# A change to a kernel

A Trainium2 kernel in raw Bass. Each change is traced through the code before it is run; then its result is given, and at the end why.

## The inputs

From the reference program:

~~~python
D_MODEL = 1024
BATCH = 1
SEQ = 256
DEPTH = 2
MLA_HEADS = 8
MLA_NOPE = 64
MLA_ROPE = 32
MLA_V = 64
Q_LORA = 384
KV_LORA = 256
ROPE_BASE = 10000.0
DSA_HEADS = 8
DSA_DIM = 64
IDX_HEADS = 8
IDX_DIM = 32
TOPK_MAX = 256
D_MIX = MLA_HEADS * MLA_V + DSA_HEADS * DSA_DIM
N_EXPERTS = 16
N_GROUPS = 4
EXPERTS_PER_GROUP = N_EXPERTS // N_GROUPS
TOP_K_EXPERTS = 2
GROUP_SCORE_K = 2
D_FF_EXPERT = 512
ALPHA = (2.0 * DEPTH) ** 0.25
BETA = (8.0 * DEPTH) ** -0.25
Q_BLOCK = 128
LN_EPS = 1e-5
RMS_EPS = 1e-6
SPLIT_SIZES = (Q_LORA, KV_LORA, MLA_ROPE, DSA_HEADS * DSA_DIM, DSA_DIM, DSA_DIM,
               IDX_HEADS * IDX_DIM, IDX_DIM, IDX_HEADS)
SPLIT_POINTS = tuple(int(v) for v in np.cumsum(SPLIT_SIZES)[:-1])
IN_COLS = int(sum(SPLIT_SIZES))
DSA_V_START = int(sum(SPLIT_SIZES[:5]))
CTX_LEN = 256
GRID_W = 64
N_EVEN = (DEPTH + 1) // 2
N_ODD = DEPTH // 2
DEEPNORM_ALPHA = (2.0 * DEPTH) ** 0.25
DEEPNORM_BETA = (8.0 * DEPTH) ** -0.25
N_MOD = 9
D_FF = 2816
def setup_inputs(seed=0):
    out = dict(first_inputs(seed))
    for name, value in second_inputs(seed + 1).items():
        if name != "x":
            out[name + "_2"] = value
    return out
def setup_inputs(seed=0):
    import zlib
    import numpy as np
    out = dict(_drawn_inputs(seed))
    spreads = {}
    factors = {'q_norm_g': 8.0,
     'kv_norm_g': 8.0,
     'router_bias': 4.081,
     'ctx_2': 7.544,
     'c_ctx_2': 3.819,
     'ada_b_2': 6.797,
     'gdn_a_log_2': 8.0,
     'gdn_dt_bias_2': 3.738,
     'gdn_out_norm_2': 33.965,
     'cf_dw_bias_2': 8.0,
     'cf_ln_g_2': 34.213,
     'cf_ln_b_2': 32.575,
     'attn_q_norm_2': 24.559,
     'attn_k_norm_2': 29.685}
    for name, (base, spread) in spreads.items():
        noise = np.random.default_rng([zlib.crc32(name.encode()), seed]).standard_normal(out[name].shape)
        drawn = base * np.exp(spread * noise) if base else spread * noise
        out[name] = __import__('jax').numpy.asarray(drawn.astype(out[name].dtype))
    for name, factor in factors.items():
        out[name] = (out[name] * factor).astype(out[name].dtype)
    return out
~~~

## The kernel

This version passes the check below. Parts that the changes do not touch are left out, as marked.

~~~python
from contextlib import ExitStack
import numpy as np
import concourse.bass as bass
from concourse import mybir
F32 = mybir.dt.float32
F32R = mybir.dt.float32r
ALU = mybir.AluOpType
ACT = mybir.ActivationFunctionType
AXX = mybir.AxisListType.X
P = 128
D = 1024
DC = D // P
T = 256
TT = T // P
# ... lines 15 to 22 left out
E_N, E_F = 16, 512
MOE_CH = E_N * E_F // P
DFF = 2816
FF_CH = DFF // P
GH, GD = 4, 128
GCONV, CCONV = 5, 31
CCH = 4
AH, AKV, AD = 8, 2, 128
# ... lines 31 to 39 left out
HALVES = 4
GROUPS, PER_GROUP = 4, 4
BIG_CHUNKS = PER_GROUP * E_F // P
PAIRS = BIG_CHUNKS // 2
RANK_SLOTS = (P, 88, 64)
RANK_AT = (0, P, P + 88)
SPLIT_SLOTS = P + 88
# ... lines 47 to 52 stand in the diff
ACT_ORDER1 = "E0 P0 B0 E1 P1 B1 E2 P2 B2 E3 P3 B3".split()
DVE_ORDER1 = "h1 a1 A0 b1 N0 A1 c1 O0 N1 A2 O1 N2 A3 O2 N3 O3".split()
MOD_IN_ATTEND = {"Q1": 4, "T3": 2}
# ... lines 56 to 62 left out
    table, at = {}, 0
# ... lines 64 to 69 left out
COLS, NCOLS = columns([(f"{n}{layer}", c) for layer in range(DEPTH) for n, c in PER_LAYER] + [
    ("cond", 2 * DC), ("gconv", 12 * GCONV), ("cconv", CCH * CCONV), ("cbias", CCH), ("clng", CCH), ("clnb", CCH),
    ("qn", 1), ("kn", 1), ("rbias", E_N), ("alog", 2 * GH), ("dtb", 2 * GH), ("outn", GD), ("rw", DC * E_N), ("ln_eps", 1), ("rms_eps", 1)])
CONS, NCONS = columns([
    ("ident", P), ("mean_of", P), ("part_of", 32), ("perm32", P), ("permA", P), ("cos32", T), ("sin32", T), ("cosA", T), ("sinA", T),
    ("causal", TT * T), ("dist", TT * T), ("first4", 4), ("first16", E_N), ("count4", 4), ("rank_base", 4), ("pick", 23), ("tri0", P), ("tri1", P),
    ("lvl0", LEVELS * P), ("lvl1", LEVELS * P), ("fold", 2)])
class Stage:
    def __init__(self, name, base, marks):
        self.name, self.base, self.u0, self.split_units = name, dict(base), None, None
        self.names, self.total, self.seen = {}, {}, {"pe": 0, "act": 0, "dve": 0}
        for eng in ("pe", "act", "dve"):
            m = marks.get(eng, [])
            self.names[eng] = {} if isinstance(m, int) else {n: i + 1 for i, n in enumerate(m)}
# ... lines 84 to 86 left out
    def v(self, eng, name):
        return self.base[eng] + (name if isinstance(name, int) else self.names[eng][name])
    def one(self, eng, name):
        self.seen[eng] += 1
        assert self.names[eng][name] == self.seen[eng], (self.name, eng, name, self.seen[eng])
        return 1
# ... lines 93 to 107 left out
def build(nc, w, out):
    with ExitStack() as ctx:
        def sb(name, shape):
            return ctx.enter_context(nc.sbuf_tensor(name, shape, F32))
        def sem(name):
            return ctx.enter_context(nc.semaphore(name))
# ... lines 114 to 116 left out
        X = sb("X", [P, DC, N2])
# ... lines 118 to 124 left out
        def part(memory, name, shape, dt=F32R):
            return memory.enter_context(nc.sbuf_tensor(name, shape, dt))
        with ExitStack() as both_:
            w_hi, w_lo = part(both_, "w_hi", [P, HALVES, D]), part(both_, "w_lo", [P, HALVES, D])
            with ExitStack() as one:
                x_hi, x_lo = part(one, "x_hi", [P, DC, N2]), part(one, "x_lo", [P, DC, N2])
                h_hi, h_lo = part(one, "h_hi", [P, FF_SEGS[0], N2]), part(one, "h_lo", [P, FF_SEGS[0], N2])
            with ExitStack() as other:
# ... lines 133 to 139 stand in the diff
        ps = ctx.enter_context(nc.psum_tensor("ps", [P, 8, 512], F32))
        pe_done, act_done, dve_done = sem("pe_done"), sem("act_done"), sem("dve_done")
        act_step, dve_step = sem("act_step"), sem("dve_step")
# ... lines 143 to 150 left out
        xin_done, xhi_done, xlo_done = sem("xin_done"), sem("xhi_done"), sem("xlo_done")
# ... lines 152 to 159 left out
        group_ids = ctx.enter_context(nc.sbuf_tensor("group_ids", [P, GROUPS], mybir.dt.int32))
# ... lines 161 to 167 left out
        router_w = cols[:, COLS["rw"][0]:COLS["rw"][0] + DC * E_N].rearrange("p (k e) -> p k e", k=DC)
# ... lines 169 to 171 left out
        kept_at = {name: i for i, name in enumerate(FOLDED)}
        FED = {of[4]: name for name, of in FOLDED.items() if of[4]}
        ones = con("pick", 11, 1).broadcast_to([P, P])
        class Space:
            def __init__(self, at=0, end=AREA, base=area):
                self.at, self.end, self.base = at, end, base
            def take(self, *shape):
                n = int(np.prod(shape))
                v = self.base[:, self.at:self.at + n]
                self.at += n
                assert self.at <= self.end, self.at
                names = "abcd"[:len(shape)]
                if len(shape) > 1:
                    v = v.rearrange(f"p ({' '.join(names)}) -> p {' '.join(names)}", **dict(zip(names, shape)))
# ... lines 186 to 196 stand in the diff
        QA, KVA, DQ, IQ, KR = s.take(QC, T), s.take(KVC, T), s.take(4, T), s.take(2, T), s.take(T)
        IK, DK, KN = s.take(T), s.take(T), s.take(4, T)
        DV, V = s.take(TT, VD), s.take(TT, H * VD)
        IW, QN, QR = s.take(TT, H), s.take(4, T), s.take(2, T)
        S1, PT1 = [s.take(2048), s.take(2048)], [s.take(16, P), s.take(16, P)]
        SC, SB, top8 = s.take(TT, 2, T), s.take(TT, H, T), s.take(8)
        RB1, mx1, inv1 = s.take(2, 4, P), s.take(H), s.take(H)
        RT = HM[:, :, T:N2]
        OT1 = HM[:, :, 0:T]
        s = Space()
        CI = s.take(12, 2, T + GCONV - 1)
        QKV = s.take(12, N2)
        pair_at = s.at
        GL, VAL = s.take(CCH, 2, T + CCONV - 1), s.take(CCH, N2)
        pair_end = s.at
        SGt = tmp
        Zr, AB, Gg, Bb = s.take(4, 512), s.take(4, 16), s.take(4, 8), s.take(4, 8)
        St, CF = s.take(2, GH * P), s.take(CCH, N2)
        gp = s.take(4, 40)
# ... lines 216 to 218 left out
        s = Space()
        rowK, rowV, OR = s.take(4, GH, P), s.take(4, GH, P), s.take(4, GH, P)
        assert s.at <= 12 * 2 * (T + GCONV - 1)
        big = [Y[:].rearrange("p a b -> p (a b)"), HM[:].rearrange("p a b -> p (a b)")]
        half = (pair_end - pair_at) // 2
        def per_direction(d):
            a, b = Space(0, 4096, big[d]), Space(pair_at + d * half, pair_at + (d + 1) * half)
            names = ("gB", "bB", "DEC", "MT", "AT", "XT", "Xi", "R")
            got = {n: a.take(GH, P) for n in names}
            got.update({n: b.take(GH, P) for n in ("Yv", "QS", "ET0", "ET1")})
            got["VB"] = Space(tail_at + d * 544).take(GH, P)
            got["sm"] = Space(tail_at + d * 544 + 512).take(32)
            return got
        DN = [per_direction(0), per_direction(1)]
        s = Space()
        AQ, AK, SQq, SQk = s.take(AH, T), s.take(AKV, N2), s.take(AH, T), s.take(AKV, N2)
        AV, S2, PT2 = s.take(4, AKV * AD), [s.take(2048), s.take(2048)], [s.take(16, P), s.take(16, P)]
        RB2, mx2, inv2 = s.take(2, 4, P), s.take(4), s.take(4)
        OT2 = HM[:, :, 0:T]
        now = {"pe": 0, "act": 0, "dve": 0}
        stages, streams, unit_count = {}, [], [0]
        def stage(name, **marks):
# ... lines 241 to 243 left out
            stages[name] = st
            return st
        def stream(st, tensor, n, first, step, width=UNIT, split=False):
# ... lines 247 to 250 left out
            for c in range(n):
                streams.append((lambda picked, c=c: tensor[c], width, lo_done if split else pe_done, first + c * step))
# ... lines 253 to 262 left out
        MOE_UNITS, RAW_DONE = [("A", 0, 0), ("B", 0, 0)], {}
        for p_ in range(PAIRS):
            if p_:
                MOE_UNITS.append(("D", 0, p_ - 1))
            MOE_UNITS += [("A", 0, p_ + 1), ("B", 0, p_ + 1)] if p_ < PAIRS - 1 else [("D", 0, p_)]
# ... lines 268 to 270 left out
            MOE_UNITS += third_units
        for p_ in range(2 * PAIRS + 2):
            if p_ < 2 * PAIRS:
# ... lines 274 to 279 stand in the diff
            st = stage(name)
            st.layer, st.u0 = l, unit_count[0]
            st.h0, st.c0, st.b0, st.f0, st.r0, st.s0, st.y0 = [count[k] for k in "hcbfusy"]
            tensors = {"A": w["moe_up"][l][0], "B": w["moe_up"][l][1], "D": w["moe_down"][l]}
            for key in MOE_UNITS:
                kind, rank, p_ = key
                def source(picked, kind=kind, rank=rank, p_=p_):
                    return tensors[kind][picked[rank] * PAIRS + p_]
                done = (raw_used, st.r0 + RAW_DONE[key]) if rank == 3 else (lo_done, st.h0 + HALF_AT[key] + 2)
                streams.append((source, UNIT, *done))
            unit_count[0] += len(MOE_UNITS)
            order_at[st.u0] = st
            st.split_units = [i for i, u in enumerate(MOE_UNITS) if u[1] < 3]
            st.unit_at = {u: st.u0 + i for i, u in enumerate(MOE_UNITS)}
# ... lines 294 to 299 left out
            count["y"] += len(RANK_SLOTS)
        order_at = {}
        def ffn_stage(name, segments, wu, wd, n, modulated=None):
            st = stage(name)
            st.segments, st.modulated = segments, modulated
            st.h0, st.c0, st.b0, st.x0, st.k0 = count["h"], count["c"], count["b"], count["x"], count["k"]
# ... lines 306 to 314 left out
            count.update(h=h, c=st.c0 + c, b=st.b0 + DC * len(segments), x=st.x0 + DC, k=st.k0 + (0 if name in FED else DC))
        sites, site_banks, mod_unit_at, sessions = {}, {}, [], []
        def modulation_site(key, n, banks, first_in=None):
# ... lines 318 to 321 left out
            for q in range(q0, q0 + n):
                mod_unit_at.append(unit_count[0])
                streams.append((lambda picked, q=q: w["ada"][q // MOD_UNITS][q % MOD_UNITS], UNIT, mod_product, q + 1))
                unit_count[0] += 1
        for l in range(DEPTH):
# ... lines 327 to 339 left out
                modulation_site(n + u, m, (6, 7))
            out_stage(n + "out", w["w_o"][l])
            ln_stage(n + "ln1", True)
# ... lines 343 to 349 stand in the diff
            moe_stage(n + "moe", l)
            ln_stage(n + "ln2")
            modulation_site(n + "ln2", 2, (4, 5), n + "ln2")
        for l in range(DEPTH):
# ... lines 354 to 359 left out
            if l == 0:
                order = [f"c{c}" for c in range(20)]
                st = stage(n + "in", pe=order + ["ab", "z"], act=order + ["ab"] + [f"silu{c}" for c in range(12)] + ["z"],
# ... lines 363 to 372 left out
                for i in range(4):
                    both = lambda *names: [f"{x}.{d}" for x in names for d in range(2)]
                    lv = both("Y0") + [x for j in range(1, LEVELS) for x in both(f"Y{j}", f"Z{j}")]
                    stage(f"{n}scan{i}", pe=both("A", "B") + lv + both("V", "O"),
                          act=both("exp") + both("qs") + both(*[f"Y{j}" for j in range(1, LEVELS)]) + both("vn"),
                          dve=both("inp") + both("dec") + both("mt") + both("at") + both(*[f"X{j}" for j in range(LEVELS)]))
# ... lines 379 to 381 left out
            else:
                order = [f"q{c}" for c in range(AH)] + [f"k{c}" for c in range(AKV)] + ["v"]
                st = stage(n + "in", pe=order, act=order)
# ... lines 385 to 394 left out
        assert len(mod_unit_at) == DEPTH * MOD_UNITS, len(mod_unit_at)
        def enter(eng, name):
            st = stages[name]
            if st.base["pe"]:
                eng.wait_ge(pe_done, st.base["pe"])
                eng.wait_ge(act_done, st.base["act"])
                eng.wait_ge(dve_done, st.base["dve"])
            return st
        def fl(ap):
            return ap.rearrange("p h k -> p (h k)")
        def fill_ring(sp):
            picked = None
            for u, (source, width, done, value) in enumerate(streams):
                if u in order_at:
                    n = f"b1.{order_at[u].layer}.router"
# ... lines 410 to 416 stand in the diff
        def unit_here(pe, u, i=None):
            value = 16 * (u // SLOTS + 1)
            pe.wait_ge(arrived[u % SLOTS], value if i is None else value + 16 * i)
            return ring[:, u % SLOTS, :]
        def dot(pe, dst, pairs, count=None):
            for n, (a, b) in enumerate(pairs):
                ins = pe.matmul(dst, a, b, start=(n == 0), stop=(n == (count or len(pairs)) - 1))
            return ins
# ... lines 425 to 428 left out
        def split_hi(act, st, j, i):
# ... lines 430 to 436 left out
            act.activation(w_hi[:, j % HALVES, :], ring[:, u % SLOTS, (j % 2) * D:(j % 2 + 1) * D], ACT.Copy)\
               .then_inc(hi_done, 1)
        def split_lo(dve, st, j, i):
# ... lines 440 to 442 left out
            dve.tensor_tensor(w_lo[:, j % HALVES, :], ring[:, u % SLOTS, (j % 2) * D:(j % 2 + 1) * D],
                              w_hi[:, j % HALVES, :].bitcast(F32), ALU.subtract).then_inc(lo_done, 1)
        def split_first(eng, split, follows, first=0, last=HALVES):
            if follows:
                for j in range(first, last):
                    split(eng, stages[follows], j, None)
        def ffn_pe(pe, name, n, xh, xl, hh, hl):
            st = stages[name] if name in FED else enter(pe, name)
# ... lines 451 to 463 left out
            def up_first():
                pairs = [half(e, None) for e in range(2)]
                for k in range(DC):
                    pe.wait_ge(xlo_done, st.x0 + k + 1)
                    for e, (hi, lo) in enumerate(pairs):
# ... lines 469 to 472 left out
            def down(j, f, i, hidden, last):
                hi, lo = half(j, i)
                for at, d in enumerate((4, 5, 6, 7, 0, 1, 2, 3) if hidden else range(DC)):
# ... lines 476 to 483 left out
            for seg, m in enumerate(st.segments):
# ... lines 485 to 507 left out
        def steps(eng, count, body, turn, first=0):
            for s_ in range(first):
                body(s_, None)
            turns = (count - first) // turn
            if turns:
                with eng.Fori(0, turns) as i:
                    for s_ in range(turn):
                        body(first + s_, i)
            for s_ in range(first + turns * turn, count):
                body(s_, None)
        def ffn_act(act, name, l, n, src, xh):
# ... lines 519 to 521 left out
            def second_half(k):
                shift, scale = st.modulated
                act.activation(Y[:, k, T:N2], X[:, k, T:N2], ACT.Identity, scale=MD[:, l, scale, k, 1:2],
# ... lines 525 to 532 left out
            for k in range(DC if name not in FED else 0):
# ... lines 534 to 539 left out
                act.activation(xh[:, k, 0:n], src[:, k, 0:n], ACT.Copy).then_inc(xhi_done, 1)
# ... lines 541 to 557 left out
        def ffn_dve(dve, link, name, l, n, src, xh, xl, hh, hl, gate):
            st = enter(dve, name)
            total = 3 * sum(st.segments)
            split = lambda j, i: split_lo(dve, st, j, i)
            def low(k):
                dve.wait_ge(xhi_done, st.x0 + k + 1)
                dve.wait_ge(xin_done, st.k0 + k + 1)
                dve.tensor_tensor(xl[:, k, 0:n], src[:, k, 0:n], xh[:, k, 0:n].bitcast(F32), ALU.subtract).then_inc(xlo_done, 1)
# ... lines 566 to 568 left out
            else:
                shift, scale = st.modulated
                for k in range(DC):
                    dve.tensor_scalar(Y[:, k, 0:T], X[:, k, 0:T], MD[:, l, scale, k, 0:1], MD[:, l, shift, k, 0:1], ALU.mult, ALU.add)\
# ... lines 573 to 576 left out
                dve.wait_ge(xlo_done, st.x0 + DC)
# ... lines 578 to 581 left out
            for seg, m in enumerate(st.segments):
                links = 2
                def chunk(s_, i):
# ... lines 585 to 596 left out
                    dve.tensor_tensor(hl[:, f, 0:n], t, hh[:, f, 0:n].bitcast(F32), ALU.subtract).then_inc(hid_done, 1)
# ... lines 598 to 640 left out
        def out_pe(pe, name, src, n):
# ... lines 642 to 644 left out
            for d in range(DC):
                wt = unit_here(pe, st.u0 + d // 2)
                o = (d % 2) * D
                dot(pe, ps[:, d, 0:n], [(wt[:, o + k * P:o + (k + 1) * P], src(k)) for k in range(DC)]).then_inc(pe_done, 1)
# ... lines 649 to 681 left out
        def ln_act(act, link, name, n, g, b, follows=None):
# ... lines 683 to 688 left out
            act.activation(row[:, 1, 0:n], ps[:, 1, 0:n], ACT.Copy).then_inc(act_done, st.one("act", "squares"))
# ... lines 690 to 703 left out
        def ln_dve(dve, link, name, n, follows=None):
# ... lines 705 to 736 left out
        def folded_act(act, name, n):
# ... lines 738 to 740 left out
            for k in range(DC):
# ... lines 742 to 745 left out
                ins.then_inc(xhi_done if feeds else hm_done, 1)
        def folded_dve(dve, name, n):
# ... lines 748 to 750 left out
            def low(k):
                dve.wait_ge(xhi_done, stages[feeds].x0 + k + 1)
# ... lines 753 to 755 left out
                ins.then_inc(xlo_done, 1)
# ... lines 757 to 769 left out
        def keep_x_act(act, name, n):
            g, b = [f"ln{x}{name[-1]}{name[3]}" for x in "gb"]
            for k in range(DC):
                act.wait_ge(y_scaled, DC * kept_at[name] + k + 1)
                act.activation(X[:, k, 0:n], Y[:, k, 0:n], ACT.Identity, scale=col(g, k), bias=col(b, k)).then_inc(x_kept, 1)
# ... lines 775 to 875 left out
        def in1_pe(pe, n):
            st = enter(pe, n)
            for c in range(14):
# ... lines 879 to 882 left out
                dot(pe, ps[:, c % 8, 0:T], [(wt[:, o + k * P:o + (k + 1) * P], X[:, k, 0:T]) for k in range(DC)])\
# ... lines 884 to 886 left out
            for t in range(TT):
                ins = dot(pe, ps[:, 6 + t, 0:72], [(X[:, k, t * P:(t + 1) * P], wt[:, k * 72:(k + 1) * 72]) for k in range(DC)])
            ins.then_inc(pe_done, st.one("pe", "rows"))
            pe.drain().then_inc(pe_done, 1)
        def copy_marked(act, st, bank, pairs, mark):
            act.wait_ge(pe_done, st.v("pe", mark))
            for dst, src in pairs:
                ins = act.activation(dst, src, ACT.Copy)
            ins.then_inc(act_done, st.one("act", mark))
        def in1_act(act, n):
# ... lines 897 to 899 left out
            for c, dst in enumerate(plain):
                copy_marked(act, st, c % 8, [(dst, ps[:, c % 8, 0:T])], f"c{c}")
            act.wait_ge(pe_done, st.v("pe", "rows"))
            for t in range(TT):
                act.activation(IW[:, t, :], ps[:, 6 + t, 0:H], ACT.Copy, scale=H ** -0.5)
                ins = act.activation(DV[:, t, :], ps[:, 6 + t, H:H + VD], ACT.Copy)
            ins.then_inc(act_done, st.one("act", "rows"))
            act.drain().then_inc(act_done, 1)
        def rms1_pe(pe, n):
# ... lines 909 to 911 left out
            dot(pe, ps[:, 0, 0:T], [(mean_of, HM[:, k, 0:T]) for k in range(QC)])
            dot(pe, ps[:, 1, 0:T], [(mean_of, HM[:, QC + k, 0:T]) for k in range(KVC)]).then_inc(pe_done, st.one("pe", "sums"))
# ... lines 914 to 934 left out
        def up1_pe(pe, n):
            st = enter(pe, n)
            modulation_kept(pe, n[:-2] + "rms")
            for c in range(6):
                wt = unit_here(pe, st.u0 + c // 3)
                o = (c % 3) * QC * P
                dot(pe, ps[:, c, 0:T], [(wt[:, o + k * P:o + (k + 1) * P], QA[:, k, :]) for k in range(QC)])\
                    .then_inc(pe_done, st.one("pe", f"c{c}"))
            wt = unit_here(pe, st.u0 + 2)
            for c in range(6, 10):
# ... lines 945 to 947 left out
                dot(pe, ps[:, c % 8, 0:T], [(wt[:, o + k * P:o + (k + 1) * P], KVA[:, k, :]) for k in range(KVC)])\
                    .then_inc(pe_done, st.one("pe", f"c{c}"))
            pe.wait_ge(act_done, st.v("act", "c3"))
            for t in range(TT):
                ins = dot(pe, ps[:, 2 + t, :], [(KVA[:, k, t * P:(t + 1) * P], wt[:, 1024 + k * 512:1024 + (k + 1) * 512])
# ... lines 953 to 955 left out
        def up1_act(act, n):
# ... lines 957 to 962 left out
            ins = act.activation(V, ps[:, 2:2 + TT, :], ACT.Copy)
            ins.then_inc(act_done, st.one("act", "rows"))
            act.drain().then_inc(act_done, 1)
        def rope1_pe(pe, n):
            st = enter(pe, n)
            index_scores(pe, 1).then_inc(pe_done, st.one("pe", "I1"))
            for c, src in enumerate((QR[:, 0, :], QR[:, 1, :], KR)):
# ... lines 970 to 999 left out
        def select_keys(dve, link, t):
            score, left = SC[:, t, 0, :], SC[:, t, 1, :]
            link(dve.tensor_scalar(score, left, TAKEN, None, ALU.is_equal))
            link(dve.tensor_scalar(score, score, 1.0, -NEG, ALU.subtract, ALU.mult))
# ... lines 1004 to 1040 left out
                        ins = pe.matmul(ps[e * VD:(e + 1) * VD, 4, i * P:(i + 1) * P], v, PT[:, HEAD_AT[h] * TT + s_, :], start=s_ == 0,
                                        stop=s_ == TT - 1, tile_position=(0, e * VD), skip_group_check=True)
            return ins
# ... lines 1044 to 1049 stand in the diff
            for t in range(TT):
                ins = pe.transpose(ps[:, t, 0:E_N], row[0:E_N, 0, tile(t)], ident[0:E_N, 0:E_N])
            ins.then_inc(pe_done, st.one("pe", "logits"))
            modulation_kept(pe, n[:-len("router")] + "ln1")
            for t in range(TT):
                for k in range(DC):
                    ins = pe.transpose(ps[:, 2 + 2 * t + k // 4, (k % 4) * P:(k % 4 + 1) * P], X[:, k, tile(t)], ident)
                ins.then_inc(pe_done, st.one("pe", f"turn{t}"))
            pe.wait_ge(dve_done, st.v("dve", "groups"))
            ing = [R[:, 4, 4 * t:4 * t + 4] for t in range(TT)]
            dot(pe, ps[:, 6, 0:4], [(ones, ing[0]), (ones, ing[1])])
            dot(pe, ps[:, 6, 4:8], [(con("tri0"), ing[0])])
            dot(pe, ps[:, 6, 8:12], [(ones, ing[0]), (con("tri0"), ing[1])]).then_inc(pe_done, st.one("pe", "counts"))
            pe.wait_ge(act_done, st.v("act", "turn0"))
            modulation(pe, n, site_banks[n])
            pe.wait_ge(dve_done, st.v("dve", "select"))
            for r, (a, m) in enumerate(zip(RANK_AT, SIDE_ROWS)):
                for t in range(TT):
# ... lines 1068 to 1079 stand in the diff
            st = enter(act, n)
            act.activation(row[0:E_N, 0, 0:T], ps[0:E_N, 6, 0:T], ACT.Exp, scale=-1.0).then_inc(act_done, st.one("act", "exp"))
            for k in range(DC):
# ... lines 1083 to 1089 stand in the diff
            for r, m in enumerate(SIDE_ROWS):
                ins = act.activation(ST_[0:m, r, :], ps[0:m, 7 - r // 2, (r + 1) % 2 * T:((r + 1) % 2 + 1) * T], ACT.Copy)
            ins.then_inc(act_done, st.one("act", "sides"))
# ... lines 1093 to 1107 stand in the diff
            ge = lambda i: R[:, i, :].rearrange("p (g e) -> p g e", e=4)
            tg = lambda i: R[:, i, 0:8].rearrange("p (t g) -> p t g", t=TT)
            link(dve.tensor_scalar(te(0), ps[:, 0:TT, 0:E_N], 1.0, None, ALU.add))
            link(dve.reciprocal(flat(1), flat(0)))
            link(dve.tensor_tensor(te(2), te(1), outer(col("rbias", 0, E_N), TT), ALU.add))
# ... lines 1113 to 1124 left out
            def first_best(values, weights, onehot, n_):
                link(dve.tensor_reduce(best, values, AXX, ALU.max))
                link(dve.tensor_tensor(onehot, values, inner(best, n_), ALU.is_equal))
                link(dve.tensor_tensor(onehot, onehot, outer(weights, TT), ALU.mult))
                link(dve.tensor_reduce(best, onehot, AXX, ALU.max))
                link(dve.tensor_tensor(onehot, onehot, inner(best, n_), ALU.is_equal))
            first_best(tg(3), con("first4"), tg(4), 4)
            ing = R[:, 4, 0:8]
            dve.tensor_scalar(R[:, 5, 0:8], ing, 1.0, -NEG, ALU.subtract, ALU.mult).then_inc(dve_done, st.one("dve", "groups"))
# ... lines 1134 to 1139 stand in the diff
            link(dve.scalar_tensor_tensor(key, ps[:, 6, 0:4], 4.0, con("first4"), ALU.mult, ALU.add))
            link(dve.tensor_tensor(sq(1), outer(key, 4), inner(key, 4), ALU.is_gt))
            link(dve.tensor_reduce(place, sq(1), AXX, ALU.add))
            link(dve.tensor_tensor(sq(2), outer(place, 4), inner(con("count4"), 4), ALU.is_equal))
# ... lines 1144 to 1146 left out
            dve.tensor_copy(group_ids[:], pick_).then_inc(dve_done, st.one("dve", "order"))
            slot, inbig = M4[:, 5, 8:8 + TT], M4[:, 6, 8:8 + TT]
# ... lines 1149 to 1151 left out
            link(dve.tensor_tensor(two(5), ps[:, 6, 4:12].rearrange("p (t g) -> p t g", t=TT), outer(base, TT), ALU.add))
            dve.tensor_reduce(inbig, two(6), AXX, ALU.add)
            link(dve.tensor_tensor(two(5), two(5), tg(4), ALU.mult))
# ... lines 1155 to 1162 stand in the diff
            link(dve.tensor_tensor(flat(6), flat(6), flat(7), ALU.add))
            link(dve.tensor_tensor(flat(6), flat(6), flat(1), ALU.mult))
            link(dve.tensor_reduce(best, te(6), AXX, ALU.add))
            link(dve.reciprocal(R[:, 11, 0:TT], best))
            link(dve.tensor_tensor(G, te(6), inner(R[:, 11, 0:TT], E_N), ALU.mult))
            mine = M4[:, 7, 0:8]
            dve.tensor_reduce(two(7), G.rearrange("p t (g j) -> p t j g", g=GROUPS), AXX, ALU.add).then_inc(dve_done, st.one("dve", "gates4"))
# ... lines 1170 to 1181 stand in the diff
            def up_big(i):
                if i:
                    pe.wait_ge(hid_done, st.c0 + 2 * i)
                for hh in range(HALVES):
                    hi, lo = half(HALF_AT["A", 0, i] + hh)
                    for c in range(2):
                        for e in range(2):
                            for q in range(2):
                                at, k = q * N2 + e * T + c * P, 2 * hh + q
                                ins = three(pe, ps[:, c, e * T:(e + 1) * T], hi[:, at:at + P], lo[:, at:at + P],
                                            m_hi[:, k, :], m_lo[:, k, :], k == e == 0, e == 1 and k == DC - 1)
                    ins.then_inc(half_used, 1)
            def down_big(i):
                for f in range(2):
# ... lines 1196 to 1200 left out
                    for d in range(DC):
                        ins = three(pe, acc(d), hi[:, d * P:(d + 1) * P], lo[:, d * P:(d + 1) * P],
# ... lines 1203 to 1208 stand in the diff
                                  start=True, stop=True)
                for r, (a, m) in enumerate(zip(RANK_AT, SIDE_ROWS)):
                    ins = dot(pe, ps[0:m, 6, 4 * r:4 * r + 4], [(S_[:, t, a:a + m], M4[:, 7, 4 * t:4 * t + 4]) for t in range(TT)])
                ins.then_inc(gates_up, 1)
            def up_third(i):
                if i:
                    pe.wait_ge(third_copied, st.layer * PAIRS + i)
                for hh, kind in enumerate("AB"):
                    wt = unit_here(pe, st.unit_at[kind, 3, i])
                    for q in range(4):
                        k = 4 * hh + q
                        for e in range(2):
                            at = q * N2 + e * T
                            ins = pe.matmul(ps[64 * e:64 * e + 64, 2, 0:T], XG[:, k, SPLIT_SLOTS:SLOT_N], wt[:, at:at + T],
# ... lines 1223 to 1237 left out
            def up_small(i):
                r, p_ = divmod(i, PAIRS)
                a, m = RANK_AT[r], RANK_SLOTS[r]
# ... lines 1241 to 1252 left out
            def turn_small(i):
                m = RANK_SLOTS[i // PAIRS]
# ... lines 1255 to 1258 left out
            def down_small(i):
                r, p_ = divmod(i, PAIRS)
                m = RANK_SLOTS[r]
# ... lines 1262 to 1276 left out
            def send_back(nth, r):
                back(pe, nth, r)
                done = r == 1
                for d in range(DC):
                    if r < 2:
                        rows_, at = slice(0, RANK_SLOTS[r]), d * P
                    else:
                        rows_, at = slice(d // 4 * 64, d // 4 * 64 + 64), d % 4 * P
                    ins = pe.matmul(acc(d), YR[rows_, r, at:at + P], ST_[rows_, r, :], start=False, stop=done, skip_group_check=True)
                    if done:
                        ins.then_inc(banks_full, 1)
            for i in range(PAIRS):
                up_big(i)
                if i == 0:
                    gates()
# ... lines 1292 to 1314 left out
        def moe_act(act, n):
# ... lines 1316 to 1324 left out
            def third_copy(i):
# ... lines 1326 to 1328 left out
                act.activation(HT3[:, i % 2, :, :].rearrange("p a b -> p (a b)"), ps[:, 2, T:T + P], ACT.Copy).then_inc(third_copied, 1)
            for i in range(PAIRS):
# ... lines 1331 to 1339 left out
                if i == 0:
                    act.wait_ge(gates_up, st.layer + 1)
                    act.activation(gate_b[:].rearrange("p (a b) t -> p a (b t)", a=2), ps[:, 4:6, :], ACT.Copy)
                    act.activation(GS, ps[:, 6, 0:12].rearrange("p (a b) -> p a b", b=4), ACT.Copy).then_inc(gates_in, 1)
# ... lines 1344 to 1346 left out
                if i == 0:
                    act.activation(xg_hi[:], XG[:, :, 0:SPLIT_SLOTS], ACT.Copy).then_inc(slots_hi, 1)
# ... lines 1349 to 1352 left out
            act.activation(YR[:, 2, 0:512], ps[:, 3, :], ACT.Copy).then_inc(back_act, 1)
# ... lines 1354 to 1356 left out
            def rows_out(r):
                act.wait_ge(half_used, st.h0 + HALF_AT["D", 1 + r, PAIRS - 1] + 2)
                m = RANK_SLOTS[r]
                act.activation(YR[0:m, r, 0:512], ps[0:m, 2, :], ACT.Copy).then_inc(back_act, 1)
            def copied(i):
                m = RANK_SLOTS[i // PAIRS]
                act.wait_ge(small_turned, st.s0 + i + 1)
                act.activation(e_hi[:, 2 * (i % 2):2 * (i % 2) + 2, 0:m], ps[:, i % 2, 0:T].rearrange("p (a b) -> p a b", a=2)[:, :, 0:m], ACT.Copy)\
                   .then_inc(small_hi, 1)
            act.wait_ge(hid_done, st.c0 + BIG_CHUNKS)
            for i in range(2 * PAIRS):
                r, p_ = divmod(i, PAIRS)
                h, m = HALF_AT["A", 1 + r, p_], RANK_SLOTS[r]
# ... lines 1370 to 1384 left out
        def moe_dve(dve, link, n):
# ... lines 1386 to 1393 left out
            for i in range(PAIRS):
# ... lines 1395 to 1400 left out
                for c in (2 * i, 2 * i + 1):
# ... lines 1402 to 1409 left out
                    dve.tensor_tensor(e_lo[:, c % HALVES, :], t, e_hi[:, c % HALVES, :].bitcast(F32), ALU.subtract).then_inc(hid_done, 1)
                split(*(("B", 0, i + 1) if i < PAIRS - 1 else ("A", 1, 0)))
                if i == 0:
                    dve.wait_ge(slots_hi, st.layer + 1)
                    dve.tensor_tensor(xg_lo[:], XG[:, :, 0:SPLIT_SLOTS], xg_hi[:].bitcast(F32), ALU.subtract).then_inc(slots_lo, 1)
# ... lines 1415 to 1425 left out
            def rest(i):
# ... lines 1427 to 1429 left out
                dve.tensor_tensor(e_lo[:, at, 0:m], ps[:, i % 2, 0:T].rearrange("p (a b) -> p a b", a=2)[:, :, 0:m],
                                  e_hi[:, at, 0:m].bitcast(F32), ALU.subtract).then_inc(small_lo, 1)
# ... lines 1432 to 1618 left out
        def conv_pe(pe, n):
            st = enter(pe, n)
            dot(pe, ps[:, 0, :], [(mean_of, CF[:, c, :]) for c in range(CCH)]).then_inc(pe_done, st.one("pe", "mean"))
            pe.wait_ge(act_done, st.v("act", "sq"))
            dot(pe, ps[:, 1, :], [(mean_of, Y[:, c, :]) for c in range(CCH)]).then_inc(pe_done, st.one("pe", "var"))
# ... lines 1624 to 1703 left out
        def scan_pe(pe, n, step):
# ... lines 1705 to 1726 left out
            for j in range(LEVELS):
                for d in range(2):
                    b, m = 4 * d, DN[d]
                    pe.wait_ge(dve_done, st.v("dve", f"X{j - 1}.{d}" if j else f"mt.{d}"))
# ... lines 1731 to 1749 left out
            for d in range(2):
                m = DN[d]
                pe.wait_ge(dve_done, st.v("dve", f"X{LEVELS - 1}.{d}"))
# ... lines 1753 to 1764 left out
        def scan_act(act, link, n):
# ... lines 1766 to 1780 left out
            for j in range(1, LEVELS):
                for d in range(2):
                    act.wait_ge(pe_done, st.v("pe", f"Y{j}.{d}"))
                    act.activation(fl(DN[d]["Yv"]), ps[:, 4 * d + 3, :], ACT.Copy).then_inc(act_done, st.one("act", f"Y{j}.{d}"))
            for d in range(2):
                act.wait_ge(pe_done, st.v("pe", f"V.{d}"))
                act.activation(fl(DN[d]["bB"]), ps[:, 4 * d + 3, :], ACT.Copy).then_inc(act_done, st.one("act", f"vn.{d}"))
            act.drain().then_inc(act_done, 1)
        def scan_dve(dve, link, n, step):
# ... lines 1790 to 1829 left out
            for j in range(LEVELS):
                for d in range(2):
# ... lines 1832 to 1834 left out
                    if j == 0:
                        dve.tensor_tensor(m["XT"], outer(ident, GH), m["ET0"], ALU.subtract)
                        dve.wait_ge(pe_done, st.v("pe", f"Y0.{d}"))
                        dve.tensor_tensor(m["Xi"], outer(ident, GH), ps[:, b + 3, :].rearrange("p (h i) -> p h i", h=GH),
                                          ALU.subtract).then_inc(dve_done, st.one("dve", f"X0.{d}"))
# ... lines 1840 to 1844 left out
                    dve.tensor_tensor(fl(m["XT"]), fl(m["XT"]), ps[:, b + 1, :], ALU.subtract)\
                       .then_inc(dve_done, st.one("dve", f"X{j}.{d}"))
                    dve.wait_ge(dve_done, st.v("dve", f"X{j}.{d}"))
# ... lines 1848 to 1990 left out
        def _(sp):
            sp.dma_start(X[:, :, 0:T], w["x"]).then_inc(x_in, 16)
            fill_ring(sp)
            for part_ in range(2):
                sp.wait_ge(out_ready, part_ + 1)
                sp.dma_start(out[:, 4 * part_:4 * part_ + 4, :], X[:, 4 * part_:4 * part_ + 4, 0:T]).then_inc(out_done, 16)
            sp.wait_ge(out_done, 32)
        @block.scalar
        def _(act):
# ... lines 2000 to 2004 left out
            act.dma_start(X[:, :, T:N2], w["ctx"]).then_inc(ctx_in, 16)
# ... lines 2006 to 2218 left out
        both = np.stack([a[k][l].reshape(E_N, 2, HALVES, P, 2, T) for k in ("w_gate", "w_up")])
        mu.append(both.transpose(2, 1, 5, 4, 3, 0, 6).reshape(2, 2 * E_N, P, UNIT))
        md.append(grouped(a["w_down"][l].reshape(MOE_CH, P, D), 2))
    w.update(w_in=np.stack(w_in), w_in_rows=np.stack(rows_), w_q_up=np.stack(qup), w_ukv=np.stack(ukv), w_o=np.stack(wo),
             moe_up=np.stack(mu), moe_down=np.stack(md))
# ... lines 2224 to 2256 left out
    for name, (at, n) in COLS.items():
# ... lines 2258 to 2262 left out
def kernel(**inputs):
# ... lines 2264 to 2273 left out
    got = np.asarray(r.results[0]["out_x"])
    return np.ascontiguousarray(got.transpose(2, 1, 0).reshape(1, T, D))
~~~

## The check

Each version is built for the chip and then run in the instruction-level simulator with its race detector on. The run must end, and the outputs must be finite and agree with the reference within bounds. A version can fail by a data race, a semaphore race, a deadlock, NaN or inf, wrong values, a read of memory that it has not written, or a refusal by the build. The simulator fills memory that was never written with NaN and refuses most reads of bytes that still belong to an earlier tile.

## Change 1, to the kernel above

~~~diff
--- before.py
+++ after.py
@@ -47,6 +47,7 @@
 SLOT_N = sum(RANK_SLOTS)
 SIDE_ROWS = (P, 88, P)
 SIDE_N = sum(SIDE_ROWS)
+ROUTING = DC * SLOT_N + 3 * PER_GROUP + 3 * T + SIDE_N + 4 * 64 + 32 * E_N + TT * E_N + 16 * 16
 FF_SEGS = (12, 10)
 MOD_UNITS = N_MOD * D // 256
 PE_ORDER1 = "Q0 Q1 T0 B0 M0 Q2 T1 B1 M1 Q3 T2 B2 M2 T3 B3 M3".split()
@@ -133,7 +134,12 @@
                 m_hi, m_lo = part(other, "m_hi", [P, DC, T]), part(other, "m_lo", [P, DC, T])
                 e_hi, e_lo = part(other, "e_hi", [P, HALVES, T]), part(other, "e_lo", [P, HALVES, T])
                 gate_b = part(other, "gate_b", [P, PER_GROUP, T], F32)
+                with ExitStack() as early:
+                    XT_lo = part(early, "XT_lo", [P, TT, D])
                 xg_hi, xg_lo = part(other, "xg_hi", [P, DC, SPLIT_SLOTS]), part(other, "xg_lo", [P, DC, SPLIT_SLOTS])
+                S_r = part(other, "S_r", [P, TT, SIDE_N])
+                part(other, "routing", [P, ROUTING])
+                XT_hi = part(other, "XT_hi", [P, TT, D])
         HM = sb("HM", [P, DC, N2])
         AREA = 24000
         area = sb("area", [P, AREA])
@@ -186,11 +192,12 @@
                 return v
         SQ = Space(4096).take(DC, N2)
         VM = Space(12288).take(DC, N2)
-        s = Space(11264 + 2 * DC * SPLIT_SLOTS)
+        s = Space(11264 + 2 * DC * SPLIT_SLOTS + TT * SIDE_N)
+        S_ = S_r[:].bitcast(F32)
         XG, GS = s.take(DC, SLOT_N), s.take(len(RANK_SLOTS), PER_GROUP)
-        S_, ST_, SLOTS_ = s.take(TT, SIDE_N), s.take(len(RANK_SLOTS), T), s.take(SIDE_N)
+        ST_, SLOTS_ = s.take(len(RANK_SLOTS), T), s.take(SIDE_N)
         HT3, R, G, M4 = s.take(2, 2, 64), s.take(16, 2 * E_N), s.take(TT, E_N), s.take(16, 16)
-        XT_ = Space(s.at).take(TT, D)
+        assert s.at == 11264 + 2 * DC * SPLIT_SLOTS + TT * SIDE_N + ROUTING
         YR = s.take(len(RANK_SLOTS), D)
         GB = s.take(TT * PER_GROUP, P)
         s = Space()
@@ -274,6 +281,7 @@
                 MOE_UNITS += [("A", 1 + p_ // PAIRS, p_ % PAIRS), ("B", 1 + p_ // PAIRS, p_ % PAIRS)]
             if p_ >= 2:
                 MOE_UNITS.append(("D", 1 + (p_ - 2) // PAIRS, (p_ - 2) % PAIRS))
+        FIRST_UNITS = next(i for i, u in enumerate(MOE_UNITS) if u[1])
         HALF_AT = {u: 2 * i for i, u in enumerate(u for u in MOE_UNITS if u[1] < 3)}
         HALF_N = 2 * len(HALF_AT)
         def moe_stage(name, l):
@@ -343,7 +351,7 @@
             modulation_site(n + "ln1", 4, (4, 5))
             st = stage(n + "router", pe=["logits", "turn0", "turn1", "counts", "sides", *[f"got{k}" for k in range(DC)]],
                        act=["exp", "turn0", "turn1", "sides", *[f"got{k}" for k in range(DC)]],
-                       dve=["groups", "order", "select", "gates4", "gates"])
+                       dve=["groups", "rest0", "order", "select", "rest1", "gates4", "gates"])
             st.x0 = count["x"]
             count["x"] += DC
             modulation_site(n + "router", 2, (2, 3))
@@ -410,7 +418,9 @@
                     enter(sp, n)
                     sp.dma_start(SLOTS_, w["slots"]).then_inc(slots_in, 16)
                     sp.wait_ge(dve_done, stages[n].v("dve", "order"))
-                    picked = [sp.value_load(group_ids[0:1, k:k + 1], min_val=0, max_val=GROUPS - 1) for k in range(GROUPS)]
+                    picked = [sp.value_load(group_ids[0:1, 0:1], min_val=0, max_val=GROUPS - 1)]
+                if u - FIRST_UNITS in order_at:
+                    picked += [sp.value_load(group_ids[0:1, k:k + 1], min_val=0, max_val=GROUPS - 1) for k in range(1, GROUPS)]
                 if u >= SLOTS:
                     sp.wait_ge(*streams[u - SLOTS][2:])
                 sp.dma_start(ring[:, u % SLOTS, 0:width], source(picked)).then_inc(arrived[u % SLOTS], 16)
@@ -1044,6 +1054,8 @@
         def spread1(out_, inverse):
             return (out_.rearrange("p b (e d) -> p b e d", e=2),
                     inverse.rearrange("p (e b) -> p b e", e=2).unsqueeze(3).broadcast_to([P, 4, 2, VD]))
+        def got_bank(k):
+            return k if k < 6 else k - 4
         def router_pe(pe, n):
             st = enter(pe, n)
             pe.wait_ge(act_done, st.v("act", "exp"))
@@ -1068,12 +1080,13 @@
                     ins = pe.transpose(ps[0:m, 7 - r // 2, (r + 1) % 2 * T + t * P:(r + 1) % 2 * T + (t + 1) * P], S_[:, t, a:a + m], ident)
             ins.then_inc(pe_done, st.one("pe", "sides"))
             pe.wait_ge(act_done, st.v("act", "turn1"))
+            pe.wait_ge(dve_done, st.v("dve", "rest1"))
             for k in range(DC):
                 if k == 2:
                     modulation_kept(pe, n)
-                if k == 6:
-                    pe.wait_ge(act_done, st.v("act", "sides"))
-                dot(pe, ps[:, k, 0:SLOT_N], [(XT_[:, t, k * P:(k + 1) * P], S_[:, t, 0:SLOT_N]) for t in range(TT)])\
+                if k >= 6:
+                    pe.wait_ge(act_done, st.v("act", f"got{k - 4}"))
+                dot(pe, ps[:, got_bank(k), 0:SLOT_N], [(x_[:, t, k * P:(k + 1) * P], S_r[:, t, 0:SLOT_N]) for x_ in (XT_hi, XT_lo) for t in range(TT)])\
                     .then_inc(pe_done, st.one("pe", f"got{k}"))
             pe.drain().then_inc(pe_done, 1)
         def router_act(act, n, follows):
@@ -1083,7 +1096,7 @@
                 act.activation(m_hi[:, k, :], X[:, k, 0:T], ACT.Copy).then_inc(xhi_done, 1)
             for t in range(TT):
                 act.wait_ge(pe_done, st.v("pe", f"turn{t}"))
-                act.activation(XT_[:, t, :].rearrange("p (a b) -> p a b", a=2), ps[:, 2 + 2 * t:4 + 2 * t, :], ACT.Copy)\
+                act.activation(XT_hi[:, t, :].rearrange("p (a b) -> p a b", a=2), ps[:, 2 + 2 * t:4 + 2 * t, :], ACT.Copy)\
                    .then_inc(act_done, st.one("act", f"turn{t}"))
             act_copies(act, n)
             act.wait_ge(pe_done, st.v("pe", "sides"))
@@ -1093,15 +1106,17 @@
             tables_silu(act)
             for k in range(DC):
                 act.wait_ge(pe_done, st.v("pe", f"got{k}"))
-                act.activation(XG[:, k, :], ps[:, k, 0:SLOT_N], ACT.Copy).then_inc(act_done, st.one("act", f"got{k}"))
+                act.activation(XG[:, k, :], ps[:, got_bank(k), 0:SLOT_N], ACT.Copy).then_inc(act_done, st.one("act", f"got{k}"))
                 if k % 2:
                     split_hi(act, stages[follows], k // 2, None)
             act.drain().then_inc(act_done, 1)
         def router_dve(dve, link, n, l, follows):
             st = enter(dve, n)
-            for k in range(DC):
-                dve.wait_ge(xhi_done, st.x0 + k + 1)
-                dve.tensor_tensor(m_lo[:, k, :], X[:, k, 0:T], m_hi[:, k, :].bitcast(F32), ALU.subtract).then_inc(xlo_done, 1)
+            def turned_rest(t):
+                dve.wait_ge(act_done, st.v("act", f"turn{t}"))
+                dve.tensor_tensor(XT_lo[:, t, :].rearrange("p (a b) -> p a b", a=2), ps[:, 2 + 2 * t:4 + 2 * t, :],
+                                  XT_hi[:, t, :].rearrange("p (a b) -> p a b", a=2).bitcast(F32), ALU.subtract)\
+                    .then_inc(dve_done, st.one("dve", f"rest{t}"))
             dve.wait_ge(pe_done, st.v("pe", "logits"))
             flat = lambda i: R[:, i, :]
             te = lambda i: R[:, i, :].rearrange("p (t e) -> p t e", t=TT)
@@ -1134,6 +1149,7 @@
             link(dve.tensor_tensor(ge(2), ge(2), inner(ing, 4), ALU.mult))
             dve.wait_ge(dve_done, st.v("dve", "groups"))
             link(dve.tensor_tensor(ge(2), ge(2), inner(R[:, 5, 0:8], 4), ALU.add))
+            turned_rest(0)
             sq = lambda i: M4[:, i, :].rearrange("p (a b) -> p a b", a=4)
             key, place, pick_, base = [M4[:, 0, 4 * i:4 * i + 4] for i in range(4)]
             dve.wait_ge(pe_done, st.v("pe", "counts"))
@@ -1155,8 +1171,13 @@
             link(dve.tensor_reduce(slot, two(5), AXX, ALU.add))
             dve.wait_ge(slots_in, 16 * (l + 1))
             for t in range(TT):
-                ins = dve.tensor_scalar(S_[:, t, :], SLOTS_, slot[:, t:t + 1], None, ALU.is_equal)
+                ins = dve.tensor_scalar(S_r[:, t, :], SLOTS_, slot[:, t:t + 1], None, ALU.is_equal)
             ins.then_inc(dve_done, st.one("dve", "select"))
+            turned_rest(1)
+            for k in range(DC):
+                dve.wait_ge(xhi_done, st.x0 + k + 1)
+                dve.tensor_tensor(m_lo[:, k, :], X[:, k, 0:T], m_hi[:, k, :].bitcast(F32), ALU.subtract).then_inc(xlo_done, 1)
+            split_first(dve, split_lo, follows, 0, 2)
             first_best(te(2), con("first16"), te(6), E_N)
             link(dve.scalar_tensor_tensor(flat(2), flat(6), NEG, flat(2), ALU.mult, ALU.add))
             first_best(te(2), con("first16"), te(7), E_N)
@@ -1170,12 +1191,14 @@
             dve.wait_ge(dve_done, st.v("dve", "gates4"))
             link(dve.tensor_tensor(two(8), two(7), inner(inbig, PER_GROUP), ALU.mult))
             dve.tensor_copy(GB, inner(M4[:, 8, 0:8], P)).then_inc(dve_done, st.one("dve", "gates"))
-            split_first(dve, split_lo, follows)
+            split_first(dve, split_lo, follows, 2)
             dve.drain().then_inc(dve_done, 1)
         def acc(d):
             return ps[:, 4 + d // 2, d % 2 * T:(d % 2 + 1) * T]
         def moe_pe(pe, n):
-            st = enter(pe, n)
+            st, routed = stages[n], stages[n[:-3] + "router"]
+            pe.wait_ge(act_done, routed.v("act", "got1"))
+            pe.wait_ge(xlo_done, routed.x0 + DC)
             def half(h):
                 pe.wait_ge(lo_done, st.h0 + h + 1)
                 return w_hi[:, h % HALVES, :], w_lo[:, h % HALVES, :]
@@ -1203,6 +1226,8 @@
                                     e_hi[:, c % HALVES, :], e_lo[:, c % HALVES, :], c == 0 and d % 2 == 0, False)
                     ins.then_inc(half_used, 1)
             def gates():
+                pe.wait_ge(act_done, routed.v("act", f"got{DC - 1}"))
+                pe.wait_ge(dve_done, routed.v("dve", "gates"))
                 for j in range(PER_GROUP):
                     for t in range(TT):
                         pe.matmul(ps[:, 4 + j // 2, j % 2 * T + t * P:j % 2 * T + (t + 1) * P], GB[:, t * PER_GROUP + j, :], ident,
~~~

### Trace

1. Hunks in order.
   - `ROUTING`: a word count.
   - Tensors `XT_lo` (in a closed `early` stack), `S_r`, `routing` and `XT_hi`: float32r names over the region later covered by `HM` and `area`.
   - `Space` start moved by `TT * SIDE_N`; `S_` becomes a bitcast of `S_r`; `XT_` is dropped; an assert is added.
   - `FIRST_UNITS`: index of the first unit whose rank is not 0.
   - Router marks: `rest0` and `rest1` are added to dve.
   - `fill_ring`: one group id is loaded at `order`, the other three at `u0 + FIRST_UNITS`.
   - `got_bank`: k = 6, 7 go to banks 2, 3. PE waits `rest1`, then `got2`/`got3`; each product takes four terms.
   - ACT: writes `XT_hi`, reads `got_bank(k)`.
   - DVE: `turned_rest(0)` after the groups ops, `turned_rest(1)` after `select`; the `m_lo` loop moves later; `split_first` is cut in two.
   - `moe_pe`: `enter` is replaced by two waits; `gates()` gains two.

2. Layout, in words. `w_hi`, `w_lo` take 8192, `m_*` 4096, `e_*` 2048, `gate_b` 1024: 15360. `HM` covers the first 4096, so area offset 11264 is where `xg_hi` starts. `xg_*` take 2·1728 = 3456, so `S_r` is at area 14720 and holds 2·344 = 688, ending at 15408, the new `Space` start. The takes are 2240 + 12 + 768 + 344 + 256 + 512 + 32 + 256 = 4420, and `ROUTING` is the same sum. `s.at` is 19828 and the assert holds. `YR` ends at 22900, `GB` at 23924, under 24000.
   Could allocator padding of `routing` (17680 bytes) push `XT_hi` into `GB`? A few words of shift leave it ending near 21880, below 22900. The layout closes.

3. `XT_lo` is 2048 words at area 11264 to 13312, under `xg_hi` (1728) and the first 320 words of `xg_lo`. Is it overwritten before PE reads it? `act.activation(xg_hi[:], ...)` is in `moe_act`, after ACT's own `act.wait_ge(pe_done, st.v("pe", "got7"))`. `xg_lo` follows `slots_hi`. PE has finished all eight products by then, so the alias is ordered.

4. Who writes the new names before they are read? `XT_hi` by ACT under `turn0`/`turn1`, `XT_lo` by `turned_rest`, `S_r` by the `is_equal` ops marked `select`. PE waits `turn1`, `select` and `rest1` before `got0`. The products pair float32r with float32r. The side transposes read `S_`, a float32 view of the same bytes, after the `select` wait. No unwritten read here.

5. `fill_ring`. At `u = u0`, `picked` has one entry; the units up to `FIRST_UNITS - 1` are rank 0 and use `picked[0]`. At `u = u0 + FIRST_UNITS`, `picked +=` appends k = 1, 2, 3 before `source(picked)` runs, so ranks 1 to 3 find their entries. `group_ids` is rewritten only by the next layer's `order`, which lies behind units that the sync queue issues after these loads. The indices hold.

6. The DVE order could lock: `split_first(..., 0, 2)` needs the hi halves that ACT writes after `got1` and `got3`. Those need PE's `got0` to `got3`, which need `select` and `rest1`, both earlier on DVE. `got6`, `got7` need only ACT's `got2`, `got3`. PE's `gates` wait is in the MoE stage and is met after DVE finishes. The printed lines show no cycle; the body of `modulation_kept` is left out.

7. Banks under the turned rows. PE's transposes write `ps[:, 2 + 2 * t + k // 4, ...]`: t = 0 fills banks 2 and 3 over 4·128 = 512 columns each, t = 1 banks 4 and 5. These banks formerly had one reader, ACT. Now `turned_rest(t)` reads `ps[:, 2 + 2 * t:4 + 2 * t, :]` on DVE too. Does every later writer of banks 2 to 5 wait for it? The `got` products do: `pe.wait_ge(dve_done, st.v("dve", "rest1"))` covers both rests, since `rest0` is the lower mark.

8. There is another writer. `modulation_site(n + "router", 2, (2, 3))` gives the router's modulation banks 2 and 3, and PE runs, in this order:
   `pe.wait_ge(dve_done, st.v("dve", "groups"))`, the `counts` products into bank 6, `pe.wait_ge(act_done, st.v("act", "turn0"))`, `modulation(pe, n, site_banks[n])`, `pe.wait_ge(dve_done, st.v("dve", "select"))`.
   The marks are `groups` = 1, `rest0` = 2, `order` = 3, `select` = 4. PE enters the modulation having seen `dve_done` at base + 1 only.
   DVE, after incrementing `groups`, runs the `ge(2)` mask ops and then `turned_rest(0)`, which waits only for ACT's `turn0` before reading all of banks 2 and 3. So both PE's modulation and DVE's rest are released by `turn0` on ACT and `groups` on DVE, and neither waits for the other. The `select` wait, which would cover `rest0`, stands after the modulation.

9. Could something else order them? `counts` runs from PE to DVE, and DVE waits for it only after `rest0`, so it gives PE nothing. ACT's `turn0` shows that ACT has read the banks, not DVE. The body of `modulation` is left out; it takes ring units and writes the site's banks, and no printed line gives it a wait on this stage's `rest0`. Its arrival waits concern modulation units queued before the MoE units, hence before the sync engine's `order` wait, so they carry no DVE progress past `groups`.

10. Consequence: PE writes into banks 2, 3 while DVE may still read them. The Trainium skill's PSUM page says that a TensorE write and a VectorE read of one bank × quadrant at the same time is a collision, not arbitrated; and if the write lands first, `XT_lo` takes modulation sums in place of the rows. Either way, these are conflicting accesses to the same banks with no ordering semaphore.

11. The remaining places. `moe_pe` without `enter`: `up_big(0)` writes banks 0, 1; ACT's `got1` shows both were copied out, and `xlo_done` at `x0 + 8` shows `m_lo` whole. Banks 4 to 6 are first written in `gates()`, after `got7` and `gates`. The weight halves wait on `lo_done`. Banks 2, 3 for `got6`, `got7` are free after `got2`, `got3`. These close.

12. Weighing: layout, ids and marks add up, and no deadlock shows. The one open fault is in the first router stage: DVE's `rest0` read of banks 2, 3 against PE's modulation write, guarded only by ACT's `turn0`. The forecast is a data race reported there, before any output could be compared; the remaining doubt is an unseen wait inside `modulation`.

Verdict before the run: it fails with a data race (chance of passing: 14 in 100).

### Result

The version failed with a data race.

~~~text
PsumBankConflict: PSUM bank conflict (core 0): DVE READ(ps) and the earlier PE WRITE(ps) both use PSUM bank 2, partitions 0-31, and nothing orders them: the earlier instruction is PE instruction #652 and engine DVE is only synchronized with PE instructions through #634.
Prior Instruction I-11865 :  PE Matmult out=[dt.float32@ps_set+1024:[[4096, 32], [1, 256]]] in=[dt.float32@ring_set+7168:[[8192, 128], [1, 256]], dt.float32@tmp_set+128:[[1024, 128], [1, 32]]] start_tensor_calc=False stop_tensor_calc=True tile_size=(128, 32) tile_position=(0, 0) 
Current Instruction I-5849 : DVE TensorTensor wait:S[act_done]>=69 out=[dt.float32r@XT_lo_set:[[2048, 128], [1, 1024]]] in=[dt.float32@ps_set+1024:[[4096, 128], [1, 1024]], dt.float32@XT_hi_set:[[2048, 128], [1, 1024]]] op=AluOpType.subtract  update:S[dve_done]++1
~~~

## Trying a fix

Step 8 found this. Instruction I-5849 is DVE's `rest0` subtract, waiting for `act_done` 69; I-11865, PE #652, is the modulation write into bank 2. DVE knows PE only through #634. PE must wait for `rest0` before `modulation`; `rest1` already guards the `got` products.

~~~diff
--- before.py
+++ after.py
@@ -1074,4 +1074,5 @@
             dot(pe, ps[:, 6, 8:12], [(ones, ing[0]), (con("tri0"), ing[1])]).then_inc(pe_done, st.one("pe", "counts"))
             pe.wait_ge(act_done, st.v("act", "turn0"))
+            pe.wait_ge(dve_done, st.v("dve", "rest0"))
             modulation(pe, n, site_banks[n])
             pe.wait_ge(dve_done, st.v("dve", "select"))
~~~

PE now writes banks 2 and 3 only after DVE has read them. No cycle should arise: `rest0` needs `groups` and ACT's `turn0`, whose PE inputs precede the new wait, and DVE waits for `counts` only afterwards. No mark or count moves. The remaining risk is a second fault that this race hid, most likely where `moe_pe` starts without `enter` or in left-out lines; the printed waits there look complete, so a pass is expected. Chance of passing: 83 in 100.

The patched version passed the check.

The run confirms that the added wait ends the reported conflict and that no second fault or deadlock hid behind it in the simulator; the patched version was not run on a chip. The patch cures the fault: `rest0` is incremented by the reading subtract itself. It makes the router's modulation products wait for that read, and keeps the whole change. The forecast named left-out lines as its remaining risk; none failed.

## Why change 1 failed

A new write over old contents of a PSUM bank is safe only if what orders it (here the waits before it, taken together) puts it after the last read of those contents by every engine that reads them. Before the change ACT alone read the turned rows, so PE's wait for `turn0` was enough.

A chip can be harmed. By the Trainium skill's PSUM page a TensorE write and a VectorE read on one bank and quadrant at once raise `PSUM_COLLISION`, and the reader mostly gets wrong data. Not run on a chip.

The trace in hindsight. The forecast was right. Step 8 decided it, by finding that the `select` wait comes too late. Step 9 rested on the left-out body of `modulation`; the message settles that doubt, since no wait in it ordered the matmul and the read.

Recounted and true: 15360 words before `xg_hi`, `S_r` at 14720 to 15408, the 4420-word sum, `s.at` 19828, `YR` to 22900, `GB` to 23924, and marks `groups` 1 to `select` 4. Step 6 left `modulation_kept` open; the patched version, which keeps the whole change, ran without a deadlock. Step 11 cleared `moe_pe` without `enter`, and the passing run agrees. Steps 2, 6, 8 and 11 hold.

To carry over. When a change adds a second engine as a reader of a PSUM bank, list every later writer of that bank, side work such as a modulation included, and check that each write is ordered after the new reader's last read, by a wait for that read's own mark, for a later mark of the same engine, or for something else that follows the read.
